# A change to a kernel

A Trainium2 kernel in raw Bass. Each change is traced through the code before it is run; then its result is given, and at the end why.

## The inputs

From the reference program:

~~~python
D_MODEL = 1024
BATCH = 1
SEQ = 512
DEPTH = 1
CHUNK = 64
Q_BLOCK = 128
MEM_TOKENS = 256
D_MIX = D_MODEL
RWKV_HEAD = 64
RWKV_WIDTH = D_MIX // 2
RWKV_HEADS = RWKV_WIDTH // RWKV_HEAD
DECAY_LORA = 64
AAA_LORA = 64
GATE_LORA = 128
RWKV_COLS = 3 * RWKV_WIDTH + DECAY_LORA + AAA_LORA + GATE_LORA
GN_EPS = 64e-5
DIFF_WIDTH = D_MIX - RWKV_WIDTH
DIFF_HEADS = 4
DIFF_VDIM = DIFF_WIDTH // DIFF_HEADS
DIFF_QKDIM = DIFF_VDIM // 2
DIFF_COLS = 3 * DIFF_WIDTH
D_IN_TOTAL = RWKV_COLS + DIFF_COLS
MEM_HEADS = 4
MEM_HEAD_DIM = D_MODEL // MEM_HEADS
D_FF = 4 * D_MODEL
RMS_EPS = 1e-5
NEG_INF = -1e30
DEPTH_2 = 2
HEAD_DIM = 128
EPS = 1e-6
N_HEADS_A = 4
A_WIDTH = N_HEADS_A * HEAD_DIM
IDX_HEADS = 8
IDX_DIM = 64
IDX_TOPK_MAX = 256
N_HEADS_B = 4
GLA_DK = 64
GLA_DV = 128
GLA_GATE_RANK = 16
GLA_TAU = 16.0
B_WIDTH = N_HEADS_B * GLA_DV
N_HEADS_C = 8
C_WIDTH = N_HEADS_C * HEAD_DIM
SB_QBLOCK = 128
ROPE_THETA = 500000.0
ROPE_FRACTION = 4
D_FF_2 = 4 * D_MODEL
def setup_inputs(seed=0):
    out = dict(first_inputs(seed))
    for name, value in second_inputs(seed + 1).items():
        if name != "x":
            out[name + "_2"] = value
    return out
def setup_inputs(seed=0):
    import zlib
    import numpy as np
    out = dict(_drawn_inputs(seed))
    spreads = {}
    factors = {'a0': 2.705,
     'k_k': 2.719,
     'lnx_b': 4.222,
     'norm_mem_w': 6.081,
     'norm_src_w': 4.614,
     'gq_a_2': 8.0,
     'gk_a_2': 8.0,
     'g_gla_2': 6.909,
     'gq_c_2': 8.0,
     'gk_c_2': 8.0}
    for name, (base, spread) in spreads.items():
        noise = np.random.default_rng([zlib.crc32(name.encode()), seed]).standard_normal(out[name].shape)
        drawn = base * np.exp(spread * noise) if base else spread * noise
        out[name] = __import__('jax').numpy.asarray(drawn.astype(out[name].dtype))
    for name, factor in factors.items():
        out[name] = (out[name] * factor).astype(out[name].dtype)
    return out
~~~

## The kernel

This version passes the check below. Parts that the changes do not touch are left out, as marked.

~~~python
from contextlib import ExitStack
import math
import numpy as np
import concourse.bass as bass
from concourse import mybir
F32 = mybir.dt.float32
F32R = mybir.dt.float32r
ACT = mybir.ActivationFunctionType
ALU = mybir.AluOpType
AX = mybir.AxisListType
LN_EXP = "natural_log_exp_and_others"
P = 128
S = 512
KT = 8
TT = S // P
# ... lines 16 to 64 left out
def constants():
# ... lines 66 to 75 left out
    def rope(name, head, width):
        rot = width // 4
        half = rot // 2
# ... lines 79 to 117 left out
        self.sems, self.own, self.n, self.latest = sems, own, {}, None
    def inc(self, name=None):
        name = name or self.own
        self.n[name] = self.n.get(name, 0) + 1
        self.latest = (self.sems[name], self.n[name])
        return self.sems[name], 1
def build(nc, x_d, mem_d, w_d, c_d, v_d, out_d):
    ctx = ExitStack()
    with ctx:
# ... lines 127 to 140 left out
        AR, AR_PARTS = sb_both("AR", [P, NA, S])
        C = sb("C", [P, N_CONST])
        V = sb("V", [P, N_VEC])
        SM = sb("SM", [P, 192])
        PB = [ctx.enter_context(nc.psum_tensor(f"PB{i}", [P, S], F32)) for i in range(8)]
        names = ["w_used", "w_round", "w_split", "x_hi", "x_lo", "vt_ev", "vt_tr", "hid_sq", "hid_hi", "half_h", "act_step",
                 "dve_step", "stage", "mem_in", "c_in", "c_rest", "v_in", "stored", "norm_h", "norm_sq", "norm_acc", "norm_ms",
                 "norm_rs", "norm_out", "sq_used", "fin_sq", "fin_used", "fin_rs1", "fin_ms2", "fin_rs2", "rs_ab", "rs_tok", "rs_tok_ev",
                 "ev_act", "ev_dve", "c_ev", "lora_in", "kk_sq", "bonus_in", "prep_mm", "prep_act", "prep_dve", "sig_ready",
                 "kkln_in", "kk_rs", "cs_ready", "exp_ready", "exp_used", "lam_in", "lam_mm", "lam_exp", "sc_mm", "sc_max",
                 "sc_exp", "prob", "tr_mm", "tr_ev", "pv_mm", "o_ev", "on_sq", "on_mm", "on_rs", "on_out", "ch_in", "ch_tr",
                 "ch_trev", "tu_mm", "tu_in", "aq_mm", "aq_ev", "bq_mm", "bq_ev", "l_in", "lv_x", "lv_xev", "lv_tu", "lv_tev",
# ... lines 153 to 159 stand in the diff
        x_in = [ctx.enter_context(nc.semaphore(f"x_in{i}")) for i in range(KT // 2)]
        slot_loaded = [ctx.enter_context(nc.semaphore(f"slot_loaded{i}")) for i in range(RING)]
        def cst(name, a=0, b=None):
            o, n = CO[name]
            return C[:, o + a:o + (n if b is None else b)]
# ... lines 165 to 167 left out
        def sc(name):
            return cst("scalars", SC[name], SC[name] + 1)
# ... lines 170 to 181 left out
        STEPS = {"diff": [(h, t) for h in range(4) for t in range(TT)],
                 "mem": [(h, t) for h in range(4) for t in range(TT)],
                 "A": [(h, t) for h in range(4) for t in range(TT)],
                 "C": [(h, t) for h in range(8) for t in range(TT)]}
# ... lines 186 to 205 left out
        def tile(t):
            return slice(t * P, (t + 1) * P)
        def pk(a, n=1, w=None):
            return AR[:, a:a + n, :].rearrange("p a (h n) -> p (a h) n", n=w)
        AQ_, BQ_, TU_, X_, L_ = ((41, 43), (45, 47), (49, 21), 51, (52, 53))
        TOKA, TOKB, TOKK, TOKV = ([pk(a, 1, 128) for a in ab] for ab in ((54, 63), (55, 56), (57, 58), (59, 60)))
        BP, KP = pk(61, 1, 128), pk(62, 1, 128)
# ... lines 213 to 215 left out
        def sub(plane, half, n):
            return AR[64 * half:64 * half + 64, plane, 64 * n:64 * n + 64]
# ... lines 218 to 225 left out
        SPLITS = {"mix": [53, 54, 55, 56, 57, 59, 60, 58], "src": None, "out": range(24, 32), "mem": range(24, 32),
# ... lines 227 to 232 left out
        SPLIT_NO = {name: n for n, name in enumerate(SPLITS)}
        def x_full(x, k):
            return MN[:, k, :] if x == "src" else MO[:, k, :] if x == "mo" else CQ[:, k, :] if x == "oc" else HN[:, k, :]
        def x_hi(x, k):
            return MNH[:, k, :] if x == "src" else arr(SPLITS[x][k], SPLITS[x][k] + 1)[:, 0, :]
        def x_lo(x, k):
            plane = 40 + k if x == "mo" else k if x == "oc" else 48 + k if x == "mlp1" else None
            return MNL[:, k, :] if x == "src" else HNR[:, k, :] if plane is None else arr(plane, plane + 1)[:, 0, :]
        IQ, IK, MISC = AR[:, 0:4, :], AR[:, 4, :], AR[:, 47, :]
        QA, KA, VA = AR[:, 6:10, :], AR[:, 10:14, :], AR[:, 14:18, :]
        GQ, GK, GV, OG = AR[:, 18:20, :], AR[:, 20:22, :], AR[:, 22:26, :], AR[:, 26:30, :]
        SCORE, RLU, T1 = AR[:, 30:34, :], AR[:, 35:37, :], AR[:, 37, :]
        WORK, EQ = AR[:, 35, :], AR[:, 36, :]
# ... lines 246 to 251 stand in the diff
        GEB, GED = AR[:, 0:2, :], AR[:, 2:4, :]
        GKT = AR[:, 38:40, :].rearrange("p a (t n) -> p (a t) n", n=256)
        GSH = AR[:, 40:42, :].rearrange("p a (t n) -> p (a t) n", n=256)
        GSQ = AR[:, 44:48, :]
        APR, APT = AR[:, 35:37, :], AR[:, 38:40, :]
        IW = SM[:, 80:112].rearrange("p (t h) -> p t h", h=8)
        TOP = SM[:, 112:120]
        NGT = SM[:, 120:121]
        GQS, GCS = SM[:, 121:122], SM[:, 122:123]
        RSTOK, GFM = SM[:, 124:128], SM[:, 128:136]
        VT = {"diff": 0, "mem": 4, "ab": 12, "c": 20}
        EV2 = 50
        EV3 = EV2 + 13
# ... lines 265 to 270 stand in the diff
        CQ, CK, CV = AR[:, 0:8, :], AR[:, 8:16, :], AR[:, 16:24, :]
        CL, CN, CPR = (AR[:, a:a + 4, :] for a in (24, 28, 32))
        CR, CSQ, CRS = (AR[:, a:a + 2, :] for a in (36, 38, 40))
        CPT = AR[:, 42:46, :]
        C_ROUNDS = range(-4, 19)
        def PT_of(name):
# ... lines 277 to 308 left out
        def _(act):
# ... lines 310 to 315 left out
            def f(out, in_, func, **k):
                return act.activation(out, in_, func, **k)
            def rstd(n, eps, w=S):
                act.wait_ge(sems["norm_ms"], n + 1)
                f(LN[:, 0:w], PB[4][:, 0:w], ACT.Ln, scale=1.0 / 1024, bias=sc(eps)).then_inc(*A.inc())
                act.wait_ge(*A.latest)
                f(RS[:, 0:w], LN[:, 0:w], ACT.Exp, scale=-0.5).then_inc(*A.inc("norm_rs"))
            def split_residual(n, x, w, sq, acc):
                for k in range(KT):
                    act.wait_ge(sems["norm_h"], RES[n] + k + 1)
                    f(x_hi(x, k), H[:, k, :], ACT.Copy, scale=w(k)).then_inc(*A.inc("x_hi"))
# ... lines 327 to 329 left out
            def round_plane(x, k):
                f(x_hi(x, k), x_full(x, k), ACT.Copy).then_inc(*A.inc("x_hi"))
            def round_x(x, norm=None):
                for k in range(KT):
                    if norm is not None:
                        act.wait_ge(sems["norm_out"], norm * KT + k + 1)
                    f(x_hi(x, k), x_full(x, k), ACT.Copy).then_inc(*A.inc("x_hi"))
# ... lines 337 to 350 left out
            for m in range(14):
                used("rwkv_lora", m)
                f(PX[:, m, 1:PW], PB[m % 4][:, :], ACT.Copy).then_inc(*A.inc("ev_act"))
# ... lines 354 to 363 left out
            for p in range(4):
                act.wait_ge(sems["prep_mm"], 8 + p + 1)
                f(GT[:, p, :], PB[4 + p][:, :], ACT.Copy).then_inc(*A.inc("prep_act"))
            for m in range(4):
                used("diff_q", m)
                f(DQ[:, m, :], PB[(14 + m) % 4][:, :], ACT.Copy, scale=0.125).then_inc(*A.inc("ev_act"))
# ... lines 370 to 373 left out
            for p in range(4):
                f(CS[:, p, :], CS[:, p, :], ACT.Exp, scale=-0.5, bias=sc("kkb")).then_inc(*A.inc("kk_rs"))
            for m in range(4):
                used("diff_k", m)
                f(DK[:, m, :], PB[(18 + m) % 4][:, :], ACT.Copy).then_inc(*A.inc("ev_act"))
            for p in range(4):
                act.wait_ge(sems["cs_ready"], p + 1)
                f(SIG[:, p, :], SIG[:, p, :], ACT.Exp, scale=-DEC).then_inc(*A.inc("exp_ready"))
                if p >= 2:
                    act.wait_ge(sems["exp_used"], p - 1)
                f(TMP[:, p % 2, :], CS[:, p, :], ACT.Exp, scale=DEC).then_inc(*A.inc("exp_ready"))
                f(CS[:, p, :], CS[:, p, :], ACT.Exp, scale=-DEC).then_inc(*A.inc("exp_ready"))
            for m in range(5):
                if m < 4:
                    used("diff_v", m)
                    f(DV[:, m, :], PB[(22 + m) % 4][:, :], ACT.Copy).then_inc(*A.inc("vt_ev"))
                if m:
                    act.wait_ge(sems["vt_tr"], VT["diff"] + m)
                    f(DV[:, m - 1, :], PB[4 + (m - 1) % 2][:, :], ACT.Copy).then_inc(*A.inc("ev_act"))
            def tr_evac(name, j, n, bank=0):
# ... lines 394 to 397 left out
                f(PT_of(name)[:, j % 2, 0:n * P], PB[bank][:, 0:n * P], ACT.Copy).then_inc(*A.inc("tr_ev"))
            steps = STEPS["diff"]
            for i in range(len(steps) + PIPE + 2):
# ... lines 401 to 419 left out
                if 0 <= j < len(steps) and steps[j][1] == TT - 1:
# ... lines 421 to 424 left out
                    f(OLN, PB[1][:, :], ACT.Ln, scale=1.0 / P, bias=sc("eps1")).then_inc(*A.inc())
                    act.wait_ge(*A.latest)
                    f(OLN, OLN, ACT.Exp, scale=-0.5).then_inc(*A.inc("on_rs"))
# ... lines 428 to 444 left out
            for t in range(TT):
# ... lines 446 to 457 left out
                f(P1, PB[6][:, :].rearrange("p (a n) -> p a n", n=P), ACT.Copy).then_inc(*A.inc("p1_ev"))
# ... lines 459 to 464 left out
                f(W1, PB[2][:, :].rearrange("p (a n) -> p a n", n=P), ACT.Copy, scale=-1.0).then_inc(*A.inc("w1_ev"))
# ... lines 466 to 471 left out
            for p in range(4):
                act.wait_ge(sems["gn_mm"], 4 + p + 1)
                f(SIG[:, p, :], PB[4 + p][:, :], ACT.Ln, scale=1.0 / 64, bias=sc("gn")).then_inc(*A.inc("gn_ln"))
            act.wait_ge(*A.latest)
            for p in range(4):
                f(SIG[:, p, :], SIG[:, p, :], ACT.Exp, scale=-0.5).then_inc(*A.inc("gn_rs"))
# ... lines 478 to 485 left out
            for m in range(8):
                used("mem_k", m)
                f(MK[:, m, :], PB[m % 4][:, 0:MEM], ACT.Copy).then_inc(*A.inc("ev_act"))
# ... lines 489 to 494 left out
            for m in range(9):
                if m < 8:
                    used("mem_v", m)
                    f(MV[:, :, tile(m)], PB[m % 4][:, 0:MEM].rearrange("p (t n) -> p t n", t=2), ACT.Copy).then_inc(*A.inc("vt_ev"))
# ... lines 499 to 502 left out
            def mem_query(m):
                used("mem_q", m)
                f(MQ[:, m, :], PB[6 + m % 2][:, :], ACT.Copy, scale=1.0 / 16).then_inc(*A.inc("ev_act"))
# ... lines 506 to 531 left out
            def mlp(n):
                for half in range(2):
                    done = 32 * n + 16 * half
                    for j in range(16):
# ... lines 536 to 538 left out
                        f(MAH[:, j, :], RL[:, j % 2, :], ACT.Copy).then_inc(sems["hid_hi"], 1)
            mlp(0)
            for k in range(KT):
                act.wait_ge(sems["norm_h"], RES[N_FINAL] + k + 1)
                f(x_hi("ab", k), H[:, k, :], ACT.Copy, scale=GFM[:, k:k + 1]).then_inc(*A.inc("x_hi"))
# ... lines 544 to 550 left out
            f(FLN, PB[4][:, :], ACT.Ln, scale=1.0 / 1024, bias=sc("eps1")).then_inc(*A.inc())
            act.wait_ge(*A.latest)
            f(RS1, FLN, ACT.Exp, scale=-0.5).then_inc(*A.inc("fin_rs1"))
            act.wait_ge(sems["fin_ms2"], 1)
            f(FLN, FMS, ACT.Ln, scale=1.0 / 1024, bias=sc("eps2")).then_inc(*A.inc())
            act.wait_ge(*A.latest)
            f(FLN, FLN, ACT.Exp, scale=-0.5).then_inc(*A.inc("fin_rs2"))
            def token_rs(n):
                act.wait_ge(sems["rs_tok"], n + 1)
                f(RSTOK, PB[4][:, 0:TT], ACT.Copy).then_inc(*A.inc("rs_tok_ev"))
                act.wait_ge(*A.latest)
            def scaled_tokens(dst, bank):
                for t in range(TT):
                    ins = f(dst[:, tile(t)], PB[bank][:, tile(t)], ACT.Copy, scale=RSTOK[:, t:t + 1])
                ins.then_inc(*A.inc("ev_act"))
            def head_rstd(j, bank, out, done, nm, nr):
# ... lines 567 to 569 left out
                f(out, PB[bank][:, :], ACT.Ln, scale=1.0 / P, bias=sc("eps2")).then_inc(*A.inc())
                act.wait_ge(*A.latest)
                f(out, out, ACT.Exp, scale=-0.5).then_inc(*A.inc(nr))
            for i in range(30):
# ... lines 574 to 579 left out
                if i < 5 or 18 <= i < 26:
                    dst = IQ[:, i, :] if i < 4 else IK if i == 4 else VA[:, i - 18, :] if i < 22 else GV[:, i - 22, :]
                    act.wait_ge(sems["w_used"], UNIT["i_q"] + i + 1)
                    f(dst, PB[i % 2][:, :], ACT.Copy).then_inc(*A.inc("ev_act" if i < 5 else "vt_ev"))
# ... lines 584 to 586 left out
                if i == 7:
                    for p in range(2):
                        act.wait_ge(sems["gate_in"], p + 1)
                        f(GE[1][:, p, :], GE[0][:, p, :], ACT.Abs).then_inc(*A.inc())
                    act.wait_ge(*A.latest)
                    f(GE[1], GE[1], ACT.Exp, scale=-1.0).then_inc(*A.inc())
                    act.wait_ge(*A.latest)
                    f(GE[1], GE[1], ACT.Ln, bias=sc("one")).then_inc(*A.inc("gate_ln"))
                if 8 <= i < 12:
                    for n in range(6 * (i - 8), 6 * (i - 8) + 6):
                        w = (INDEX_STEPS[n][0] + 1) * P
                        act.wait_ge(sems["idx_mm"], n + 1)
# ... lines 599 to 604 stand in the diff
                        act.wait_ge(sems["a_mm"], j - 1)
                    act.wait_ge(sems["ev_dve"], EVD[i])
                    f(SQA[:, j % 2, :], rope_plane(5 + j), ACT.Square).then_inc(*A.inc("a_sq"))
                if 11 <= i < 19:
                    head_rstd(i - 11, 2, RA[:, (i - 11) % 2, :], "a_sc", "a_mm", "a_rs")
                if i in LEVEL_AT and LEVEL_AT[i] < 7:
                    l = LEVEL_AT[i] + 1
                    act.wait_ge(sems["lv_d"], l)
                    f(GE[l % 2], GE[l % 2], ACT.Abs).then_inc(*A.inc())
                    act.wait_ge(*A.latest)
                    f(GE[l % 2], GE[l % 2], ACT.Exp, scale=-1.0 / 16).then_inc(*A.inc("lv_e"))
                if i == 12:
                    act.wait_ge(sems["g_ed"], 1)
                    f(GEB, GB, ACT.Exp, scale=1.0 / 16).then_inc(*A.inc("g_eb"))
                    f(GED, GED, ACT.Exp, scale=1.0 / 16).then_inc(*A.inc("g_ede"))
                if i == 26:
                    for n in range(2):
                        act.wait_ge(sems["ke_tr"], n + 1)
                        f(GKT[:, 2 * n:2 * n + 2, :], PB[4 + n][:, :].rearrange("p (t n) -> p t n", n=256), ACT.Copy)\
# ... lines 624 to 629 left out
            for h in range(4):
                act.wait_ge(sems["go_nm"], h + 1)
                f(GSQ[:, h, :], PB[2 + h % 2][:, :], ACT.Ln, scale=1.0 / P, bias=sc("eps2")).then_inc(*A.inc("go_ln"))
            act.wait_ge(*A.latest)
            for h in range(4):
                f(GSQ[:, h, :], GSQ[:, h, :], ACT.Exp, scale=-0.5).then_inc(*A.inc("go_rs"))
# ... lines 636 to 640 left out
            for i in range(len(steps) + PIPE):
# ... lines 642 to 650 left out
                if i >= PIPE:
                    h, t = steps[i - PIPE]
                    act.wait_ge(sems["pv_mm"], b + i - PIPE + 1)
                    f(HN[:, h, tile(t)], PB[3 + (i - PIPE) % 2][:, 0:P], ACT.Copy).then_inc(*A.inc("o_ev"))
# ... lines 655 to 665 left out
            def c_transposed(j):
# ... lines 667 to 670 left out
                f(CPT[:, j % 4, 0:w], PB[0][:, 0:w], ACT.Copy).then_inc(*A.inc("tr_ev"))
            def c_rms(c, hd):
# ... lines 673 to 675 left out
                f(CRS[:, c, :], PB[7][:, :], ACT.Ln, scale=1.0 / P, bias=sc("eps2")).then_inc(*A.inc("c_rln"))
            for r in C_ROUNDS:
# ... lines 678 to 686 left out
                for i, w in new:
                    act.wait_ge(sems["c_abs"], i + 1)
                    f(CL[:, i % 4, 0:w], CL[:, i % 4, 0:w], ACT.Exp, scale=-1.0).then_inc(*A.inc("c_exp"))
                if r % 2 == 0 and 0 <= hd - 1 < 8:
                    for c in range(2):
                        act.wait_ge(sems["c_rln"], 2 * (hd - 1) + c + 1)
                        f(CRS[:, c, :], CRS[:, c, :], ACT.Exp, scale=-0.5).then_inc(*A.inc("c_rs"))
# ... lines 694 to 716 left out
                if r % 2 and 1 <= r <= 15:
                    act.wait_ge(sems["w_used"], UNIT["c_in"] + c_unit(r // 2, 2) + 1)
                    f(CV[:, r // 2, :], PB[2][:, :], ACT.Copy).then_inc(*A.inc("vt_ev"))
# ... lines 720 to 723 left out
                if r >= 3:
                    h, t = steps[2 * r - 6]
                    act.wait_ge(sems["pv_mm"], b + 2 * r - 4)
                    f(CQ[:, h, t * P:(t + 2) * P], PB[1][:, 0:2 * P], ACT.Copy).then_inc(*A.inc("o_ev"))
# ... lines 728 to 734 left out
        def _(dve):
# ... lines 736 to 741 left out
            def tt(out, a, b, op):
                return dve.tensor_tensor(out, a, b, op)
            def stt(out, a, scalar, b, op0, op1):
                return dve.scalar_tensor_tensor(out, a, scalar, b, op0, op1)
            def ts(out, a, s1, s2, op0, op1=None):
                if op1 is None:
                    return dve.tensor_scalar(out, a, s1, None, op0)
                return dve.tensor_scalar(out, a, s1, s2, op0, op1)
# ... lines 750 to 929 left out
            def first_inverse(t):
                dve.wait_ge(sems["tu_mm"], t + 1)
                dst = [AR[:, TU_[t % 2]:TU_[t % 2] + 2, 256 * q:256 * q + 256].rearrange("p k (e n) -> p k e n", n=64) for q in range(2)]
# ... lines 933 to 953 left out
            def next_state(c):
                dve.wait_ge(sems["gu_mm"], c + 1)
                g1 = GS[(c + 1) % 3]
                tt(g1[0:64, :, 0:64], TG[0:64, :, 0:64], four(4)[0:64, :, 0:64], ALU.add).then_inc(*D.inc())
# ... lines 958 to 997 left out
            for p in range(4):
                dve.wait_ge(sems["gn_mm"], p + 1)
                stt(HN[:, p, :], PB[p][:, :], -1.0 / 64, HN[:, p, :], ALU.mult, ALU.add).then_inc(*D.inc("gn_c"))
# ... lines 1001 to 1004 left out
            for p in range(4):
                dve.wait_ge(sems["gn_rs"], p + 1)
                stt(HN[:, p, :], HN[:, p, :], vec("lnx_w", p, p + 1), SIG[:, p, :], ALU.mult, ALU.mult).then_inc(*D.inc())
            dve.wait_ge(*D.latest)
            for p in range(4):
                stt(HN[:, p, :], HN[:, p, :], vec("lnx_b", p, p + 1), BON[:, p, :], ALU.add, ALU.add).then_inc(*D.inc())
# ... lines 1011 to 1018 left out
            for i in range(len(steps) + 1):
# ... lines 1020 to 1022 left out
                if i:
# ... lines 1024 to 1027 left out
                    ts(MPR[:, j % 2, 0:MEM], MPR[:, j % 2, 0:MEM], recip(j), None, ALU.mult).then_inc(*D.inc("prob"))
# ... lines 1029 to 1037 left out
            for k in range(KT + 1):
                if k < KT:
                    dve.wait_ge(sems["w_used"], UNIT["down0b"] + 2 * (k + 1))
                    tt(H[:, k, :], H[:, k, :], PB[6 + k % 2][:, :], ALU.add).then_inc(*D.inc("norm_h"))
# ... lines 1042 to 1045 left out
                if k >= 2:
# ... lines 1047 to 1049 left out
                    tt(ACC1, ACC1, FSQ1[:, (k - 1) % 2, :], ALU.add).then_inc(*D.inc())
                    tt(ACC2, ACC2, FSQ2[:, (k - 1) % 2, :], ALU.add).then_inc(*D.inc("norm_acc" if k == KT else "fin_used"))
# ... lines 1052 to 1058 left out
            tt(COSI, cst("cos_i"), RSAB, ALU.mult).then_inc(*D.inc())
            tt(SINI, cst("sin_i"), RSAB, ALU.mult).then_inc(*D.inc())
            dve.wait_ge(*D.latest)
            ts(GQS, vec("gq_a"), P ** -0.5, None, ALU.mult).then_inc(*D.inc())
            ts(GCS, vec("gq_c"), P ** -0.5, None, ALU.mult).then_inc(*D.inc())
            def rope(j):
                cos, sin = (COSI, SINI) if j < 5 else (cst("cos_a"), cst("sin_a"))
# ... lines 1066 to 1070 left out
                tt(x, x, T1, ALU.add).then_inc(*D.inc("rope_ev"))
            def evict(i):
                dst, s_ = ((MISC, 1.0) if i == 5 else (GQ[:, i - 6, :], 0.125) if i < 8 else (GK[:, i - 8, :], 1.0) if i < 10 else
                           (rope_plane(i - 5), 1.0) if i < 18 else (OG[:, i - 26, :], 1.0))
                dve.wait_ge(sems["w_used"], UNIT["i_q"] + i + 1)
                stt(dst, PB[i % 2][:, :], s_, RSAB, ALU.mult, ALU.mult).then_inc(*D.inc("ev_dve"))
            def final_scale(k):
                stt(H[:, k, :], H[:, k, :], vec("norm_final", k, k + 1), RS1, ALU.mult, ALU.mult).then_inc(*D.inc())
            for j in range(5):
                if j >= 3:
                    evict(2 + j)
# ... lines 1082 to 1085 left out
                if j == 4:
                    dve.wait_ge(sems["iw_tr"], 1)
                    ts(IW, PB[2][:, :].rearrange("p (t n) -> p t n", n=P)[:, :, 32:40], 8 ** -0.5, None, ALU.mult, None)\
                        .then_inc(*D.inc("iw_ev"))
            evict(7)
            for p in range(2):
                dve.wait_ge(sems["gate_mm"], p + 1)
                ts(GE[0][:, p, :], PB[4 + p][:, :], vec("b_gate", p, p + 1), None, ALU.add).then_inc(*D.inc("gate_in"))
            dve.wait_ge(sems["gate_ln"], 1)
            stt(GB, GE[0], 0.0, GE[1], ALU.min, ALU.subtract).then_inc(*D.inc())
            dve.wait_ge(*D.latest)
            for p in range(2):
                dve.tensor_tensor_scan(GE[0][:, p, :], cst("reset128"), GB[:, p, :], 0.0, ALU.mult, ALU.add).then_inc(*D.inc())
            dve.wait_ge(*D.latest)
            dve.tensor_copy(GB, GE[0]).then_inc(*D.inc("gb_ready"))
            def rel(l, dst):
                s = LEVELS[l]
                g = GB.rearrange("p a (g n) -> p (a g) n", n=2 * s)
                tt(dst.rearrange("p a (g n) -> p (a g) n", n=2 * s), g, g[:, :, s - 1:s].to_broadcast([P, 1024 // (2 * s), 2 * s]),
                   ALU.subtract).then_inc(*D.inc("lv_d"))
# ... lines 1106 to 1126 stand in the diff
                .then_inc(*D.inc("g_ed"))
            def a_scale(j):
                x = rope_plane(5 + j)
                dve.wait_ge(sems["a_rs"], j + 1)
                stt(x, x, GQS if j < 4 else vec("gk_a"), RA[:, j % 2, :], ALU.mult, ALU.mult).then_inc(*D.inc("a_sc"))
            def topk_round(t, n):
                w = (t + 1) * P
                src = SCORE[:, t, 0:w] if n == 0 else WORK[:, 0:w]
                dve.wait_ge(*D.latest)
                dve.max(TOP, src).then_inc(*D.inc())
                dve.wait_ge(*D.latest)
                if n < 15:
                    dve.match_replace(WORK[:, 0:w], TOP, src, -3.0e38).then_inc(*D.inc())
                else:
                    topk_end(t)
            def topk_end(t):
                w = (t + 1) * P
                s = SCORE[:, t, 0:w]
                thr = TOP[:, 7:8]
                ts(EQ[:, 0:w], s, thr, None, ALU.is_equal).then_inc(*D.inc())
                ts(s, s, thr, None, ALU.is_gt).then_inc(*D.inc())
                dve.wait_ge(*D.latest)
                dve.tensor_reduce(NGT, s, AX.X, ALU.add).then_inc(*D.inc())
                dve.tensor_tensor_scan(WORK[:, 0:w], cst("ones", 0, 1).to_broadcast([P, w]), EQ[:, 0:w], 0.0, ALU.mult, ALU.add)\
                    .then_inc(*D.inc())
                dve.wait_ge(*D.latest)
                ts(NGT, NGT, -1.0, 128.0, ALU.mult, ALU.add).then_inc(*D.inc())
                dve.wait_ge(*D.latest)
                stt(EQ[:, 0:w], WORK[:, 0:w], NGT, EQ[:, 0:w], ALU.is_le, ALU.mult).then_inc(*D.inc())
                dve.wait_ge(*D.latest)
                tt(s, s, EQ[:, 0:w], ALU.add).then_inc(*D.inc())
                dve.wait_ge(*D.latest)
                ts(s, s, -1.0, -NEG, ALU.add, ALU.mult).then_inc(*D.inc())
            rounds = [(t, n) for t in range(1, TT) for n in range(16)]
            for i in range(11, 27):
                if 12 <= i < 18:
                    evict(i)
# ... lines 1164 to 1181 stand in the diff
                        tt(GQE, GQ, GEB, ALU.mult).then_inc(*D.inc("ke_in"))
                    if l + 3 <= 8:
                        dve.wait_ge(sems["lv_in"], 2 * l + 2)
                        if l + 2 > 2:
                            rel(l + 2, GE[l % 2])
# ... lines 1187 to 1192 left out
            evict(26)
            evict(27)
            for t in range(3):
                dve.wait_ge(sems["kv2_mm"], max(t + 1, 2))
                bank, o = (6, 256 * t) if t < 2 else (7, 0)
                dve.wait_ge(sems["g_eb"], 1)
                if t == 0:
                    dve.tensor_copy(GSH[:, 1, :], PB[bank][:, o:o + 256]).then_inc(*D.inc("sh_ev"))
                else:
                    dve.wait_ge(*D.latest)
                    for p in range(2):
                        e = t * P + P - 1
                        stt(GSH[:, t + 1, p * P:(p + 1) * P], GSH[:, t, p * P:(p + 1) * P], GEB[:, p, e:e + 1],
                            PB[bank][:, o + p * P:o + (p + 1) * P], ALU.mult, ALU.add)\
                            .then_inc(*D.inc("sh_ev" if p else None))
            evict(28)
            evict(29)
            for h in range(4):
                dve.wait_ge(sems["go_rs"], h + 1)
                stt(HN[:, 4 + h, :], PB[4 + h][:, :], vec("g_gla"), GSQ[:, h, :], ALU.mult, ALU.mult).then_inc(*D.inc("go_ev"))
# ... lines 1213 to 1216 left out
            for i in range(len(steps) + 1):
                if i < len(steps):
# ... lines 1219 to 1221 left out
                    pb = PB[i % 2]
                    if t == 0:
                        tt(pb[:, 64:P], pb[:, 64:P], cst("chunk_bias"), ALU.add).then_inc(*D.inc())
                    else:
                        tt(pb[:, 0:w], pb[:, 0:w], SCORE[:, t, 0:w], ALU.add).then_inc(*D.inc())
                    dve.wait_ge(*D.latest)
                    rd(nmax(i), pb[:, 0:w], ALU.max, negate=True).then_inc(*D.inc("sc_max"))
                if i:
# ... lines 1230 to 1234 left out
                    ts(APR[:, j % 2, 0:w], APR[:, j % 2, 0:w], recip(j), None, ALU.mult).then_inc(*D.inc("prob"))
# ... lines 1236 to 1245 left out
            def c_scale(c, h):
                x = (CQ, CK)[c][:, h, :]
                dve.wait_ge(sems["c_rs"], 2 * h + c + 1)
                stt(x, x, (GCS, vec("gk_c"))[c], CRS[:, c, :], ALU.mult, ALU.mult).then_inc(*D.inc("c_sc"))
# ... lines 1250 to 1252 left out
            def stick(i):
# ... lines 1254 to 1260 left out
                stt(la, z[:, 0:w], 0.0, nl, ALU.max, ALU.add).then_inc(*D.inc("c_nl"))
                dve.wait_ge(*D.latest)
                tt(la[:, w - P:w], la[:, w - P:w], cst("strict"), ALU.mult).then_inc(*D.inc())
# ... lines 1264 to 1269 left out
                tt(la[:, w - P:w], la[:, w - P:w], cst("strict_bias"), ALU.add).then_inc(*D.inc("c_la"))
# ... lines 1271 to 1286 left out
            for k in range(KT):
                dve.wait_ge(sems["w_used"], UNIT["down2b"] + 2 * (k + 1))
                tt(H[:, k, :], H[:, k, :], PB[6 + k % 2][:, :], ALU.add).then_inc(*D.inc("norm_h"))
        @block.tensor
        def _(pe):
# ... lines 1292 to 1301 left out
            def take(b):
                if free[b] is not None:
                    pe.wait_ge(sems[free[b][0]], free[b][1])
                    free[b] = None
            def mm(out, lhsT, rhs, start=True, stop=True, **k):
                return pe.matmul(out, lhsT, rhs, start=start, stop=stop, **k)
# ... lines 1308 to 1473 left out
            def tokens(t, n, bank):
# ... lines 1475 to 1477 left out
                for p in range(4):
                    src = (alpha(p, t), px(V0 + p, t), BP[:, p, :], KP[:, p, :])[n]
# ... lines 1480 to 1482 left out
            def chunk_products(t, name, banks, ev, *kinds):
                take(banks[0])
                take(banks[1])
                for e in range(4):
                    for k, (lhs, rhs, swap) in enumerate(kinds):
                        for c in range(2):
                            half = 1 - c if swap else c
# ... lines 1490 to 1654 left out
            for p in range(4):
                mm(PB[p][:, :], cst("bd_ones"), HN[:, p, :]).then_inc(*T.inc("gn_mm"))
                free[p] = ("gn_c", p + 1)
            for p in range(4):
                pe.wait_ge(sems["gn_sq"], p + 1)
                take(4 + p)
                mm(PB[4 + p][:, :], cst("bd_ones"), SIG[:, p, :]).then_inc(*T.inc("gn_mm"))
# ... lines 1662 to 1714 left out
            def mlp(n, nxt):
                x = f"mlp{n}"
                for half in range(2):
                    done = 32 * n + 16 * half
                    up, down = UNIT[f"up{n}{'ab'[half]}"], UNIT[f"down{n}{'ab'[half]}"]
                    def up_unit(i, j):
# ... lines 1721 to 1726 left out
                        if done and not (half == 0 and isinstance(i, int)) or not isinstance(i, int):
                            pe.wait_ge(sems["relu"], i * 4 + (done + j - 3))
                        elif half == 0:
# ... lines 1730 to 1736 left out
                    def down_unit(i, m, g):
                        w = weights(i * 4 + (down + 2 * m + g), g)
                        if g == 0 and not isinstance(i, int):
                            if half == 0:
# ... lines 1741 to 1743 left out
                        elif g == 0 and half:
# ... lines 1745 to 1762 left out
            def rope_mm(j):
                if j < 5:
                    pe.wait_ge(sems["ev_act"], EV2 + j + 1)
                else:
                    pe.wait_ge(sems["a_sc"], j - 4)
# ... lines 1768 to 1773 stand in the diff
                elif i < 5:
                    project(1, i, "ev_act", "ab", first=False if i else "unit", evbase=EV2 + i, banks=2, norm=N_FINAL)
                else:
                    project(1, i, "ev_dve", "ab", first=False, evbase=EVD[i] - 1, banks=2)
                if i == 10:
# ... lines 1779 to 1782 left out
                if i == 7:
                    pe.wait_ge(sems["ev_dve"], EVD[5])
                    for t in range(TT):
                        last = tr(PB[2][:, tile(t)], MISC[:, tile(t)])
                        if t == TT - 1:
                            last.then_inc(*T.inc("iw_tr"))
                    free[2] = ("iw_ev", 1)
                    for p in range(2):
                        take(4 + p)
                        mm(PB[4 + p][:, :], vec("gate_up", p * P, (p + 1) * P)[0:16], MISC[0:16, :]).then_inc(*T.inc("gate_mm"))
                        free[4 + p] = ("gate_in", p + 1)
                if 8 <= i < 12:
                    for n in range(6 * (i - 8), 6 * (i - 8) + 6):
                        t, h = INDEX_STEPS[n]
                        if n == 0:
                            pe.wait_ge(sems["rope_ev"], 5)
                        b = 6 + n % 2
                        r = slice(64 * (h % 2), 64 * (h % 2) + 64)
# ... lines 1801 to 1806 stand in the diff
                    take(2)
                    mm(PB[2][:, :], cst("ones"), SQA[:, j % 2, :]).then_inc(*T.inc("a_mm"))
                    free[2] = ("a_rs", j + 1)
                if i in LEVEL_AT:
                    l = LEVEL_AT[i]
                    if l:
# ... lines 1813 to 1829 stand in the diff
                    last_v = VA[:, i - 19, :] if i < 23 else GV[:, i - 23, :]
                    to_tokens(2, lambda t: last_v[:, tile(t)], VT["ab"] + i - 19, EV2 + i - 13)
                if i == 26:
                    pe.wait_ge(sems["ke_in"], 2)
                    for n in range(2):
                        take(4 + n)
                        for e in range(4):
                            t, p = 2 * n + e // 2, e % 2
                            last = tr(PB[4 + n][:, tile(e)], GKE[:, p, tile(t)])
# ... lines 1839 to 1841 left out
                if i == 27:
                    pe.wait_ge(sems["ev_act"], EV3)
                    for t in range(3):
# ... lines 1845 to 1847 left out
                        for h in range(4):
                            r = slice(64 * (h % 2), 64 * (h % 2) + 64)
                            o = (256 * t if t < 2 else 0) + P * (h // 2)
                            last = mm(PB[6 + t // 2][r, o:o + P], GKT[:, t, h * 64:h * 64 + 64], GV[:, h, tile(t)])
# ... lines 1852 to 1854 left out
                if i == 28:
                    for h in range(4):
                        take(4 + h)
                        for t in range(TT):
                            th, e = t // 2, 2 * (t % 2) + h // 2
                            mm(PB[4 + h][:, tile(t)], GV[:, h, tile(t)], ATT[:, 2 * (h % 2) + th, tile(e)],
                               start=t == 0, stop=t == 0, skip_group_check=True)
                    pe.wait_ge(sems["sh_ev"], 3)
                    for h in range(4):
                        r = slice(64 * (h % 2), 64 * (h % 2) + 64)
                        for t in range(1, TT):
                            last = mm(PB[4 + h][:, tile(t)], GSH[r, t, P * (h // 2):P * (h // 2) + P], GQE[r, h // 2, tile(t)],
# ... lines 1867 to 1870 left out
            for h in range(4):
                pe.wait_ge(sems["go_sq"], h + 1)
                take(2 + h % 2)
                mm(PB[2 + h % 2][:, :], cst("ones"), GSQ[:, h, :]).then_inc(*T.inc("go_nm"))
                free[2 + h % 2] = ("go_ln", h + 1)
            pe.wait_ge(sems["rope_ev"], 13)
            steps = STEPS["A"]
            b0 = BASE["A"]
            for i in range(len(steps) + PIPE):
                if i < len(steps):
# ... lines 1881 to 1884 left out
                    mm(PB[b][:, 0:w], QA[:, h, tile(t)], KA[:, h, 0:w]).then_inc(*T.inc("sc_mm"))
# ... lines 1886 to 1918 left out
            def c_norm(c, hd):
                pe.wait_ge(sems["c_sq"], 2 * hd + c + 1)
                take(7)
                mm(PB[7][:, :], cst("ones"), CSQ[:, c, :]).then_inc(*T.inc("c_nm"))
                free[7] = ("c_rln", 2 * hd + c + 1)
            for r in C_ROUNDS:
# ... lines 1925 to 1927 left out
                for i in (2 * r, 2 * r + 1):
                    if 0 <= i < len(steps):
# ... lines 1930 to 1934 left out
                        mm(PB[b][:, 0:w], CQ[:, h, tile(t)], CK[:, h, 0:w]).then_inc(*T.inc("sc_mm"))
# ... lines 1936 to 1996 left out
        for half in range(2):
# ... lines 1998 to 2046 left out
~~~

## The check

Each version is built for the chip and then run in the instruction-level simulator with its race detector on. The run must end, and the outputs must be finite and agree with the reference within bounds. A version can fail by a data race, a semaphore race, a deadlock, NaN or inf, wrong values, a read of memory that it has not written, or a refusal by the build. The simulator fills memory that was never written with NaN and refuses most reads of bytes that still belong to an earlier tile.

## Change 1, to the kernel above

~~~diff
--- before.py
+++ after.py
@@ -153,7 +153,7 @@
                  "lv_uev", "p1_mm", "p1_ev", "ta_mm", "ta_ev", "w1_mm", "w1_ev", "g_ev", "sa_mm",
                  "sa_ev", "gu_mm", "y_mm", "y_ev", "gn_mm", "gn_c", "gn_sq", "gn_ln", "gn_rs", "mix_out", "relu", "mlp_a",
                  "rope_mm", "rope_ev", "iw_tr", "iw_ev", "gate_mm", "gate_in", "gate_ln", "gb_ready", "idx_mm", "idx_r",
-                 "idx_acc", "a_sq", "a_mm", "a_rs", "a_sc", "lv_d", "lv_e", "lv_in", "lvl_mm", "lvl_ev", "g_eb", "g_ed",
+                 "idx_acc", "idx_ev", "idx_diag", "a_sq", "a_mm", "a_rs", "a_sc", "lv_d", "lv_e", "lv_in", "lvl_mm", "lvl_ev", "g_eb", "g_ed",
                  "gla_out", "g_ede", "ke_in", "ke_tr", "ke_ev", "kv2_mm", "sh_ev", "go_mm", "go_sq", "go_nm", "go_ln", "go_rs",
                  "go_ev", "c_sq", "c_nm", "c_rs", "c_sc", "c_rln", "c_abs", "c_exp", "c_l", "c_nl", "c_la", "c_prob"]
         sems = {n: ctx.enter_context(nc.semaphore(n)) for n in names}
@@ -246,6 +246,7 @@
         ACC1, ACC2, FSQ1, FSQ2 = AR[:, 35, :], AR[:, 36, :], AR[:, 37:39, :], AR[:, 39:41, :]
         FLN, RS1, FMS, RSAB = AR[:, 41, :], AR[:, 42, :], AR[:, 43, :], AR[:, 63, :]
         COSI, SINI = AR[:, 5, :], AR[:, 30, :]
+        DIAG = AR[:, 5:6, :].rearrange("p a (k n) -> p (a k) n", n=P)
         SQA, RA, GB = AR[:, 38:40, :], AR[:, 40:42, :], AR[:, 42:44, :]
         GE = [AR[:, 44:46, :], AR[:, 46:48, :]]
         GQE, GKE, ATT = AR[:, 48:50, :], AR[:, 50:52, :], AR[:, 52:56, :]
@@ -265,6 +266,8 @@
         EVD = {i: n + 1 for n, i in enumerate([*range(5, 18), *range(26, 30)])}
         LEVELS = [None, 1, 2, 4, 8, 16, 32, 64]
         LEVEL_AT = {11 + 2 * l: l for l in range(8)}
+        INDEX_BANK = {1: 5, 2: 3, 3: 5}
+        LEVEL_ORDER = (0, 2, 1, 3)
         INDEX_STEPS = [(t, h) for t in range(1, TT) for h in range(8)]
         def rope_plane(j):
             return IQ[:, j, :] if j < 4 else IK if j == 4 else QA[:, j - 5, :] if j < 9 else KA[:, j - 9, :]
@@ -599,6 +602,11 @@
                         if n >= 2:
                             act.wait_ge(sems["idx_acc"], n - 1)
                         f(RLU[:, n % 2, 0:w], PB[6 + n % 2][:, 0:w], ACT.Relu, scale=0.125).then_inc(*A.inc("idx_r"))
+                        if n < 2:
+                            act.wait_ge(sems["iw_ev"], 1)
+                            act.wait_ge(sems["rope_ev"], 5)
+                        f(DIAG[:, n % 4, :], cst("ident"), ACT.Copy, scale=IW[:, INDEX_STEPS[n][0], INDEX_STEPS[n][1]:INDEX_STEPS[n][1] + 1])\
+                            .then_inc(*A.inc("idx_diag"))
                 if 10 <= i < 18:
                     j = i - 10
                     if j >= 2:
@@ -1106,21 +1114,20 @@
             dve.wait_ge(*D.latest)
             rel(1, GE[1])
             rel(2, GE[0])
-            for n, (t, h) in enumerate(INDEX_STEPS):
+            def score(t):
                 w = (t + 1) * P
-                if n % 6 == 0:
-                    evict(8 + n // 6)
-                dve.wait_ge(sems["idx_r"], n + 1)
-                if h == 0:
-                    ts(SCORE[:, t, 0:w], RLU[:, n % 2, 0:w], IW[:, t, h:h + 1], None, ALU.mult, None).then_inc(*D.inc("idx_acc"))
-                else:
-                    dve.wait_ge(*D.latest)
-                    stt(SCORE[:, t, 0:w], RLU[:, n % 2, 0:w], IW[:, t, h:h + 1], SCORE[:, t, 0:w], ALU.mult, ALU.add)\
-                        .then_inc(*D.inc("idx_acc"))
+                pb = PB[INDEX_BANK[t]]
+                dve.wait_ge(sems["idx_acc"], 8 * t)
+                dve.tensor_copy(SCORE[:, t, 0:w - 64], pb[:, 0:w - 64]).then_inc(*D.inc())
+                tt(SCORE[:, t, w - 64:w], pb[:, w - 64:w], cst("chunk_bias"), ALU.add).then_inc(*D.inc("idx_ev"))
+            evict(8)
+            evict(9)
+            score(1)
+            evict(10)
+            score(2)
+            evict(11)
+            score(3)
             dve.wait_ge(*D.latest)
-            for t in range(1, TT):
-                w = (t + 1) * P
-                tt(SCORE[:, t, w - 64:w], SCORE[:, t, w - 64:w], cst("chunk_bias"), ALU.add).then_inc(*D.inc())
             dve.wait_ge(sems["idx_mm"], 24)
             b3 = GB.rearrange("p a (t n) -> p (a t) n", n=P)
             tt(GED.rearrange("p a (t n) -> p (a t) n", n=P), b3[:, :, P - 1:P].to_broadcast([P, 8, P]), b3, ALU.subtract)\
@@ -1164,18 +1171,25 @@
                 if i in LEVEL_AT:
                     l = LEVEL_AT[i]
                     mask = cst("gla_mask", 7 * P, 8 * P) if l == 0 else cst("gla_mask", (l - 1) * P, l * P)
-                    for n in range(4):
-                        dve.wait_ge(sems["lvl_mm"], 4 * l + n + 1)
-                        dst, src = (x.rearrange("p (a n) -> p a n", n=P) for x in (ATT[:, n, :], PB[4 + n][:, :]))
+                    for x, n in enumerate(LEVEL_ORDER):
+                        dve.wait_ge(sems["lvl_mm"], 4 * l + x + 1)
                         if l == 0:
+                            dst, src = (v.rearrange("p (a n) -> p a n", n=P) for v in (ATT[:, n, :], PB[4 + n][:, :]))
                             tt(dst, src, mask.unsqueeze(1).to_broadcast([P, 4, P]), ALU.mult).then_inc(*D.inc("lvl_ev"))
                         else:
-                            dve.copy_predicated(dst, mask.bitcast(mybir.dt.uint32).unsqueeze(1).to_broadcast([P, 4, P]), src)\
+                            size = LEVELS[l]
+                            dst, src = (v.rearrange("p (a g h n) -> p a g h n", a=4, h=2, n=size)[:, :, :, 1, :]
+                                        for v in (ATT[:, n, :], PB[4 + n][:, :]))
+                            some = mask.bitcast(mybir.dt.uint32).rearrange("p (g h n) -> p g h n", h=2, n=size)[:, :, 1, :]
+                            dve.copy_predicated(dst, some.unsqueeze(1).to_broadcast([P, 4, 64 // size, size]), src)\
                                 .then_inc(*D.inc("lvl_ev"))
                     if l < 7:
                         dve.wait_ge(sems["lv_e"], l + 1)
-                        tt(GQE, GQ, GE[(l + 1) % 2], ALU.mult).then_inc(*D.inc("lv_in"))
-                        tt(GKE, GK, GE[(l + 1) % 2], ALU.mult).then_inc(*D.inc("lv_in"))
+                        for dst, src, half in ((GQE, GQ, 1), (GKE, GK, 0)):
+                            size = LEVELS[l + 1]
+                            d_, s_, e_ = (v if l == 0 else v.rearrange("p a (g h n) -> p (a g) h n", h=2, n=size)[:, :, half, :]
+                                          for v in (dst, src, GE[(l + 1) % 2]))
+                            tt(d_, s_, e_, ALU.mult).then_inc(*D.inc("lv_in"))
                     else:
                         dve.wait_ge(sems["g_ede"], 1)
                         tt(GKE, GK, GED, ALU.mult).then_inc(*D.inc("ke_in"))
@@ -1768,6 +1782,17 @@
                 take(3)
                 mm(PB[3][:, :], cst("rope_i" if j < 5 else "rope_a"), rope_plane(j)).then_inc(*T.inc("rope_mm"))
                 free[3] = ("rope_ev", j + 1)
+            def index_sum(n):
+                t, h = INDEX_STEPS[n]
+                b = INDEX_BANK[t]
+                pe.wait_ge(sems["idx_r"], n + 1)
+                pe.wait_ge(sems["idx_diag"], n + 1)
+                if h == 0:
+                    take(b)
+                last = mm(PB[b][:, 0:(t + 1) * P], DIAG[:, n % 4, :], RLU[:, n % 2, 0:(t + 1) * P], start=h == 0, stop=h == 7)
+                last.then_inc(*T.inc("idx_acc"))
+                if h == 7:
+                    free[b] = ("idx_ev", t)
             for i in range(30):
                 if 18 <= i < 26:
                     project(1, i, "vt_ev", "ab", first=False, evbase=VT["ab"] + i - 18, banks=2)
@@ -1801,6 +1826,10 @@
                         take(b)
                         mm(PB[b][:, 0:(t + 1) * P], IQ[r, h // 2, tile(t)], IK[r, 0:(t + 1) * P]).then_inc(*T.inc("idx_mm"))
                         free[b] = ("idx_r", n + 1)
+                        if n:
+                            index_sum(n - 1)
+                    if i == 11:
+                        index_sum(23)
                 if 11 <= i < 19:
                     j = i - 11
                     pe.wait_ge(sems["a_sq"], j + 1)
@@ -1813,17 +1842,18 @@
                         pe.wait_ge(sems["lv_in"], 2 * l)
                     else:
                         pe.wait_ge(sems["ev_dve"], EVD[9])
-                    for n in range(4):
-                        q, th = n // 2, n % 2
-                        r = slice(64 * q, 64 * q + 64)
-                        take(4 + n)
+                    k_, q_ = (GK, GQ) if l == 0 else (GKE, GQE)
+                    for th in range(2):
+                        take(4 + th)
+                        take(6 + th)
                         for e in range(4):
                             t, p = 2 * th + e // 2, e % 2
-                            k_, q_ = (GK, GQ) if l == 0 else (GKE, GQE)
-                            last = mm(PB[4 + n][:, tile(e)], k_[r, p, tile(t)], q_[r, p, tile(t)])
-                            if e == 3:
-                                last.then_inc(*T.inc("lvl_mm"))
-                        free[4 + n] = ("lvl_ev", 4 * l + n + 1)
+                            for q in range(2):
+                                r = slice(64 * q, 64 * q + 64)
+                                last = mm(PB[4 + 2 * q + th][:, tile(e)], k_[r, p, tile(t)], q_[r, p, tile(t)])
+                                if e == 3:
+                                    last.then_inc(*T.inc("lvl_mm"))
+                        free[4 + th], free[6 + th] = ("lvl_ev", 4 * l + 2 * th + 1), ("lvl_ev", 4 * l + 2 * th + 2)
                 if 12 <= i < 20:
                     rope_mm(5 + i - 12)
                 if 19 <= i < 27:
~~~

### Trace

1. The hunks, in order.
 - Names: adds `idx_ev` and `idx_diag`.
 - `DIAG`: plane 5 of `AR` as four 128-column slots, the bytes of `COSI`.
 - Tables: `INDEX_BANK` {1:5, 2:3, 3:5} and `LEVEL_ORDER` (0,2,1,3).
 - ACT: after each Relu, writes ident scaled by an `IW` column into `DIAG[:, n % 4, :]`.
 - DVE: the 24 accumulate steps become three `score(t)` reads of banks 5, 3, 5.
 - DVE levels: new bank order, predicated copies on half the columns, half-width `GQE`/`GKE` products.
 - PE: `index_sum(n)` accumulates in PSUM and now increments `idx_acc`.
 - PE levels: q is interleaved inside e, banks 4+2q+th.

2. Semaphores: the printed names come to about 144, now 146, plus 4 `x_in` and the ring. The core has 256, of which some are reserved. `idx_acc` moves whole from DVE to PE, `idx_ev` is DVE only, `idx_diag` ACT only, so each has one producer.

3. Does `DIAG` overwrite `COSI` while a rope still reads it? `rope(j)` uses `COSI` for j < 5 only, and its last instruction increments `rope_ev`. ACT runs `act.wait_ge(sems["rope_ev"], 5)` at n=0, before the first `DIAG` write, and later slots follow on the same queue. The printed planes around it in this phase are `IQ` 0-3, `IK` 4 and `QA` 6-9, so plane 5 is otherwise free. `IW` is written under `iw_ev`, which ACT also awaits at n=0.

4. ACT reads `cst("ident")`; its definition and load wait are in omitted lines. By then ACT has waited on PE and DVE results (`rope_ev` 5, `iw_ev` after the transposes of `MISC`), which come after constant reads there. The pointer scale with `ACT.Copy` is the form of `scale=RSTOK[:, t:t + 1]`. Shapes are [128,128] against [128,1].

5. Slot reuse: at n=4 ACT rewrites slot 0. It has waited `idx_acc` >= 3, so sums 0, 1 and 2 have finished. `RLU[:, 0]` is rewritten at n=2 after `idx_acc` >= 1, when sum 0 is done. At n=23 the wait is 22, covering sum 21, the last user of `RLU` slot 1, and sum 19, the last user of `DIAG` slot 3.

6. Can PE and ACT lock up? PE goes mm0, mm1, sum0, mm2, sum1, mm3. ACT n=2 needs `idx_mm` 3 and `idx_acc` 1, both reachable without n=2. Sum 1 needs `idx_r` 2 and `idx_diag` 2 from ACT n=1. At a middle trip, ACT n=12 needs `idx_acc` 11: sum 10 follows mm11 at i=9. At the end, sum 23 follows mm23 with `idx_r` 24 and needs no later ACT work.

7. With DVE included: `score(1)` needs `idx_acc` 8, sum 7, issued after mm8 at i=9. Before it, `evict(9)` needs only projection 9, already ahead on PE. Sum 16 at i=10 does `take(5)` on `idx_ev` 1, which `score(1)` gives. `score(2)` needs 16, sum 15 after mm16. Projection 11 waits on `evict(9)`, and projection 12 on `evict(10)`, which sits after `score(1)`. ACT's square at i=10 needs `evict(10)`, and at i=11 `evict(11)` after `score(2)`; neither needs a later ACT result. `score(3)` needs 24. No cycle appears.

8. Bank ownership. Bank 5 last held the gate: `free[5]` is `gate_in` 2. Bank 3 last held rope j=4: `rope_ev` 5. Group t=2 holds bank 3 for n=8..15, through i=10; printed `rope_mm` calls return at i=12 and take `idx_ev` 2. Lines under `if i == 10` are omitted and are not guessed at. Bank 5 for t=3 waits `idx_ev` 1, and level 0 waits `idx_ev` 3.

9. Does `idx_ev`, placed only on the second read of `score`, cover the first? The PSUM page of the Trainium skill says the VectorE queue is strict FIFO, and the increment sits on an engine instruction, so it fires at that instruction's completion. The two instructions write disjoint columns of `SCORE`. The preceding `tensor_copy` is also an engine instruction on that queue, so the bank is released after both.

10. Accumulation: `start=h == 0, stop=h == 7`, equal width (t+1)*128 for all eight heads: 256, 384, 512 fp32, at most one bank. The printed interleaved matmuls go to banks 0, 1, 6 and 7, so their `first_mm` clears do not touch banks 3 or 5; the PSUM page limits the clear to the output's own bank. The sum is diag(IW) times RLU, the old value. RLU is finite, so off-diagonal zeros add nothing.

11. Removed waits: the old loop tied `RLU` to DVE through `idx_r`. Top-k later writes `WORK` and `EQ`, planes 35 and 36, which are `RLU` now read by PE. `score(3)` waited `idx_acc` 24, so all those reads are over. `GED` over `IQ` keeps its `idx_mm` 24 wait. The chunk bias is added in `score`, once per t.

12. Level order: PE increments `lvl_mm` for th=0: n=0, 2; then th=1: n=1, 3. This is `LEVEL_ORDER`. `free[4]`=4l+1, `free[6]`=4l+2, `free[5]`=4l+3, `free[7]`=4l+4, matching DVE order. Each bank receives one q only, so the two row tiles never share a bank.

13. Half products: does PE read unwritten halves? At l=0 `v if l == 0` writes `GQE` and `GKE` in full, so at l >= 1 the untouched halves hold finite older values. PE outputs only masked-off positions from them: queries are needed in the second half of a block, keys in the first. DVE has awaited `lvl_mm` 4l+4 before overwriting. At l=7 the GLA products are written full width again.

14. Predicated copy: at size 1, views are [128,4,64,1]; at size 8, [128,4,8,8]; at size 64, [128,4,1,64]. Mask, source and destination agree, with three free dims and one PSUM data input. Skipped columns are first-half queries, where a level mask coupling first-half keys to second-half queries has no ones. The mask's construction is omitted, but the `rel` reference at `s - 1` and abs decay fit only that pairing. `ATT` was fully written at l=0.

15. The weighing: no fault is found. The riskiest new access is `DIAG` over `COSI`, closed by `act.wait_ge(sems["rope_ev"], 5)`. Residual doubt lies in the omitted lines at i=10 and in the builder's view of the three-dim predicated copy. The forecast is that the version passes.

Verdict before the run: it passes the check (chance of passing: 84 in 100).

### Result

The version passed the check. It also gave the right result on a Trainium2 chip.

## Why change 1 passed

A near version read memory that it had not written, or went out of bounds:

~~~text
RuntimeError: Attempt to read data for sbuf tensor AR (id: 12) accessed memory that's potentially conflicting with
  - AR_r48_53 (line 133, 
~~~

From that version to this one:

~~~diff
--- before.py
+++ after.py
@@ -1188,5 +1188,5 @@
                         for dst, src, half in ((GQE, GQ, 1), (GKE, GK, 0)):
                             size = LEVELS[l + 1]
-                            d_, s_, e_ = (v.rearrange("p a (g h n) -> p (a g) h n", h=2, n=size)[:, :, half, :]
+                            d_, s_, e_ = (v if l == 0 else v.rearrange("p a (g h n) -> p (a g) h n", h=2, n=size)[:, :, half, :]
                                           for v in (dst, src, GE[(l + 1) % 2]))
                             tt(d_, s_, e_, ALU.mult).then_inc(*D.inc("lv_in"))
~~~

The change is most easily broken in the halved level products. `GQE` and `GKE` are planes 48 to 51 of `AR`. From level 1 on, PE reads all of each 128-column tile, `k_[r, p, tile(t)], q_[r, p, tile(t)]`, while DVE now writes only one half of every block for level 2 and later.

`v if l == 0 else` keeps this right. The DVE pass at l=0 prepares level 1 and writes both buffers in full under the name `AR`. Later passes refresh one half and leave older `AR` values in the other. Those values reach only first-half query columns, which the predicated copy skips, or second-half key rows, which the mask should exclude; its construction is left out.

The near version differs in that condition alone. At l=0 its size is `LEVELS[1]` = 1, so `GQE` gets only odd columns and `GKE` only even ones. The level-1 matmuls then read bytes still held by `AR_r48_53`, whose name fits planes starting at 48. The message names that tensor and a read of `AR`, not the reading instruction; the level-1 matmul is likely.

The deciding rule is the checker's: most reads of bytes that still belong to an earlier tensor are refused. It comes from the stated check and the message. The near version on a chip is not run.

The trace in hindsight. Step 13 decided it: it asked "does PE read unwritten halves?" and closed it with `v if l == 0`, the condition the near version lacks. It did not name the earlier holder of planes 48 to 51. The recount agrees: 144 names become 146, `idx_acc` waits are 8, 16 and 24, and `lvl_mm` reaches 4l+4. Step 15 ranked `DIAG` over `COSI` as riskiest; the near failure lay in the products instead. Steps 4 (load of `ident`), 8 (lines under `if i == 10`) and 14 (mask construction) rested partly on left-out lines. The pass settles the build's acceptance of the predicated copy and shows that those lines did not break the checked run.

To carry over. When a producer is cut to half of each block while its consumer still reads the whole buffer, check that an earlier write through the same tensor name filled the other half, and that results from that half are discarded.
